# A change to a kernel

A Trainium2 kernel in raw Bass. Each change is traced through the code before it is run; then its result is given, and at the end why.

## The inputs

From the reference program:

~~~python
D_MODEL = 1024
BATCH = 1
SEQ = 256
DEPTH = 1
N_HEADS = 8
HEAD_DIM = 64
N_KV = 2
GQA = N_HEADS // N_KV
CMP_BLOCK = 32
CMP_STRIDE = 16
SLC_BLOCK = 64
N_SLC = 16
WINDOW = 512
Q_BLOCK = 128
SLC_Q_BLOCK = 64
FORCE_SCORE = 1e4
SCALE = 1.0 / math.sqrt(HEAD_DIM)
CONV_WIDTH = D_MODEL
CONV_K = 3
D_FF = 4 * D_MODEL
EPS = 1e-6
NEG_INF = -1e30
QW = N_HEADS * HEAD_DIM
KVW = N_KV * HEAD_DIM
SPLITS = (QW, KVW, KVW, KVW, KVW, KVW, KVW, 3 * N_HEADS,
          CONV_WIDTH, CONV_WIDTH, CONV_WIDTH, D_MODEL, D_MODEL)
PROJ_WIDTH = sum(SPLITS)
SPLIT_POINTS = tuple(int(v) for v in np.cumsum(SPLITS)[:-1])
N_MEM = 256
CONV_CH = D_MODEL
CONV_WIDTH_2 = 31
HEAD_DIM_2 = D_MODEL // N_HEADS
ATTN_W = N_HEADS * HEAD_DIM_2
IDX_HEADS = 8
IDX_DIM = 64
TOPK_MAX = 256
X_HEADS = 4
X_HEAD_DIM = 128
X_W = X_HEADS * X_HEAD_DIM
D_FF_2 = 4 * D_MODEL
IN_SIZES = (CONV_CH, CONV_CH, ATTN_W, ATTN_W, ATTN_W, IDX_HEADS * IDX_DIM, IDX_DIM, IDX_HEADS, D_MODEL, D_MODEL)
def setup_inputs(seed=0):
    out = dict(first_inputs(seed))
    for name, value in second_inputs(seed + 1).items():
        if name != "x":
            out[name + "_2"] = value
    return out
def setup_inputs(seed=0):
    import zlib
    import numpy as np
    out = dict(_drawn_inputs(seed))
    spreads = {}
    factors = {'q_norm_g': 3.203,
     'k_norm_g': 3.974,
     'cmp_pos_k': 8.0,
     'norm_mix_g_2': 5.628,
     'b_gate_2': 8.0,
     'conv_b_2': 6.58,
     'conv_ln_g_2': 8.0,
     'conv_ln_b_2': 8.0,
     'norm_x_g_2': 8.0,
     'norm_mem_g_2': 8.0,
     'norm_ffn_g_2': 11.317,
     'norm_final_g_2': 8.061}
    for name, (base, spread) in spreads.items():
        noise = np.random.default_rng([zlib.crc32(name.encode()), seed]).standard_normal(out[name].shape)
        drawn = base * np.exp(spread * noise) if base else spread * noise
        out[name] = __import__('jax').numpy.asarray(drawn.astype(out[name].dtype))
    for name, factor in factors.items():
        out[name] = (out[name] * factor).astype(out[name].dtype)
    return out
~~~

## The kernel

This version passes the check below. Parts that the changes do not touch are left out, as marked.

~~~python
from contextlib import ExitStack
import numpy as np
import concourse.bass as bass
from concourse import mybir
F32 = mybir.dt.float32
F32R = mybir.dt.float32r
ALU = mybir.AluOpType
ACT = mybir.ActivationFunctionType
AX = mybir.AxisListType
P = 128
D = 1024
UC = 1024
NRAW = 5
NW = 5
EPS = 1e-6
# ... lines 16 to 19 left out
                  ("lng", 8), ("lnb", 8), ("normx", 8), ("normmem", 8), ("normffn", 8), ("qg", 1), ("kg", 3),
                  ("posk", 16), ("posv", 16)):
    PRM[_name] = _n
    _n += _w
NPRM = _n
CS = {"ident": 0, "ones": 128, "dist": 256, "causal": 640, "mhalf": 1024, "end": 1025}
C2 = {"cbias": 0, "cmask": 480, "end": 960}
SEG = ((0, 128), (128, 384))
# ... lines 28 to 33 stand in the diff
def build(nc, A, out):
    ctx = ExitStack()
    with ctx:
        def sb(name, cols, dt=F32):
            return ctx.enter_context(nc.sbuf_tensor(name, [P, cols], dt))
        def sem(name):
            return ctx.enter_context(nc.semaphore(name))
        raw = [sb(f"raw{i}", UC) for i in range(NRAW)]
# ... lines 42 to 44 left out
        ZT = sb("ZT", 8 * 512, F32R)
        OT = sb("OT", 8 * 512, F32R)
        X = sb("X", 2 * D)
# ... lines 48 to 51 left out
        PB = [ctx.enter_context(nc.psum_tensor(f"pb{i}", [P, 512], F32)) for i in range(8)]
# ... lines 53 to 78 left out
        XS = work(W0 + 4096, "XS", 2048)
        MEM = work(W0 + 10480, "MEM", 2048)
        MSQ = work(W0 + 8192, "MSQ", 1024)
# ... lines 82 to 103 left out
        GF = work(W0, "GF", 1024)
# ... lines 105 to 108 left out
        def mhalf(rows, n):
            return CST[0:rows, CS["mhalf"]:CS["mhalf"] + 1].broadcast_to([rows, n])
        def prm(name, i=0, n=1, rows=P):
            return PR[0:rows, PRM[name] + i:PRM[name] + i + n]
        st_end = [0]
        def st(n):
            st_end[0] += n
# ... lines 116 to 121 stand in the diff
        SS, SA, RS = ([st(16), st(4), st(4)] for _ in range(3))
        XR = st(2)
        GG, GE = st(48), st(48)
        ggv = GG.rearrange("p (t b h) -> p t b h", t=2, b=3)
        CM, CSUM, CRI, CGI = st(16), st(16), st(16), st(16)
        KSS, KSA, KRS = st(1)[0:30, :], st(1)[0:30, :], st(1)[0:30, :]
        IM, INM, ISM, IRI, IGI = ([st(2) for _ in range(4)] for _ in range(5))
        M8 = [[st(8), st(8)] for _ in range(2)]
        WI = st(16)
        units = []
        first, count, kind = {}, {}, {}
        order = []
        def group(name, how, w, n0, n=512, kts=8, kt0=0):
            first[name], count[name], kind[name] = len(units), kts // 2, how
# ... lines 136 to 143 left out
        for nm, o in (("c0", 2328), ("x0", 3352), ("c1", 2840), ("x1", 3864), ("b0", 1304), ("b1", 1816)):
# ... lines 145 to 171 left out
        first["b2_ki"], count["b2_ki"], kind["b2_ki"] = len(units), 1, "one"
# ... lines 173 to 203 left out
        tile_at, out_at, bank_of, bank_free = {}, {}, {}, {}
        n_tile, n_out, begin, left = 0, {"a": 0, "d": 0}, 0, [None] * 4
        for name in order:
            end = (unit_done, first[name] + count[name])
# ... lines 208 to 229 left out
        bg_in, gf_in, stored = sem("gate_bias_landed"), sem("final_gain_landed"), sem("stored")
        end_tile, end_x, end_g = sem("end_tile"), sem("end_x"), sem("end_gained")
        end_out = [sem("end_left"), sem("end_right")]
        xr_made = sem("cross_scale_made")
        squares, summed, factor, scaled = sem("squares_summed"), sem("mean_made"), sem("factor_made"), sem("rows_scaled")
# ... lines 235 to 259 left out
        right, h_sq, h_hi, h_lo = sem("right_half_copied"), sem("h_squared"), sem("h_hi_made"), sem("h_lo_made")
# ... lines 261 to 274 left out
        def sync_program(e):
            xv = A["x"].rearrange("o (t p) d -> p (o t) d", p=P)
            memv = A["mem_2"].rearrange("o (t p) d -> p (o t) d", p=P)
            outv = out.rearrange("o (t p) d -> p (o t) d", p=P)
            def load(u):
                parts, nk, n = units[u]
                view = raw[u % NRAW][:, 0:nk * n].rearrange("p (k n) -> p k n", k=nk)
                for src, c0, w in parts:
                    e.dma_start(view[:, :, c0:c0 + w], src).then_inc(raw_in[u % NRAW], 16)
            for t in range(2):
                e.dma_start(X[:, t * D:t * D + D], xv[:, t, :]).then_inc(x_in[t], 16)
# ... lines 286 to 292 left out
            b1, b2, f2 = first["b1_c0"], first["b2_cg0"], first["f2_up0"]
            for u in range(NRAW, NU):
# ... lines 295 to 298 left out
                if u == b1 + 46:
                    e.wait_ge(pv_done, 16)
                    for t in range(2):
                        e.dma_start(MEM[:, t * D:t * D + D], memv[:, t, :]).then_inc(mem_in[t], 16)
                for k, (at, name) in enumerate(((48, "b2_q1"), (58, "b2_gc0"), (62, "b2_gc1"), (66, "b2_ga0"))):
                    if u == b2 + at:
                        e.wait_ge(*out_at[name, 3 if k == 0 else 1])
                        src = A["b_gate_2"][:, 512 * k:512 * k + 512].broadcast_to([P, 512])
                        e.dma_start(BG[:, :], src).then_inc(bg_in, 16)
                if u == f2 + 24:
                    e.wait_ge(xv_done, 4)
                    e.dma_start(GF[:, :], A["norm_final_g_2"].broadcast_to([P, D])).then_inc(gf_in, 16)
# ... lines 311 to 321 stand in the diff
            def turn(o, s):
                n = s.shape[0]
                return e.transpose(o, s, ident[0:n, 0:n])
            def weights(u):
                _, nk, n = units[u]
                e.wait_ge(*((lo, u + 1) if u else (first_k, 2)))
                return (whi[u % NW][:, 0:nk * n].rearrange("p (k n) -> p k n", k=nk),
                        wlo[u % NW][:, 0:nk * n].rearrange("p (k n) -> p k n", k=nk))
# ... lines 330 to 332 left out
            def rows(name, T, ready, *sides):
                last = count[name] - 1
                for q in range(count[name]):
                    u = first[name] + q
                    n = units[u][2]
                    h, l = weights(u)
                    for t, k in ([(t, k) for t in range(2) for k in range(2)] if q == last else
# ... lines 340 to 347 left out
                        o = PB[bank_of[name, t]][:, 0:n]
                        a = kt * 512 + t * P
                        mm(o, T[:, a:a + P], h[:, k, :], kt == 0, False)
                        mm(o, T[:, a:a + P], l[:, k, :], False, False)
                        i = mm(o, T[:, a + 256:a + 256 + P], h[:, k, :], False, q == last and k == 1)
# ... lines 353 to 358 left out
            def cols_pair(name, T, ready, *sides):
                last = count[name] - 1
                for q in range(count[name]):
                    u = first[name] + q
                    h, l = weights(u)
                    for f in range(4):
                        o = PB[bank_of[name, f]]
                        if q == 0:
                            wait_bank(name, f)
                        for k in range(2):
# ... lines 369 to 371 left out
                            mm(o[:, :], h[:, k, f * P:f * P + P], T[:, kt * 512:kt * 512 + 512], kt == 0, False)
                            i = mm(o[:, 0:256], l[:, k, f * P:f * P + P], T[:, kt * 512:kt * 512 + 256],
# ... lines 374 to 380 left out
            def cols(name, T, ready, *sides):
                last = count[name] - 1
                for q in range(count[name] if name != "xq" else 2):
                    u = first[name] + q
                    h, l = weights(u)
                    for f in range(4):
                        o = PB[bank_of[name, f]][:, 0:256]
                        if q == 0:
                            wait_bank(name, f)
                        for k in range(2):
# ... lines 391 to 394 left out
                            mm(o, h[:, k, f * P:f * P + P], T[:, a:a + 256], kt == 0, False)
                            mm(o, h[:, k, f * P:f * P + P], T[:, a + 256:a + 512], False, False)
                            i = mm(o, l[:, k, f * P:f * P + P], T[:, a:a + 256], False, q == last and k == 1)
# ... lines 398 to 483 left out
            def attention1():
                for s in range(STEPS1):
# ... lines 486 to 507 left out
                    if s == 7:
                        e.wait_ge(kct_out, 1)
                        e.wait_ge(qk_out, 4)
                        for t in range(2):
                            for f in range(4):
                                for p in range(2):
                                    r = slice(64 * p, 64 * p + 64)
                                    a = 256 * t + 30 * f
                                    i = mm(PB[7 - p][:, a:a + 30], TT[r, TQ + f, t * P:t * P + P], KCT[r, :],
# ... lines 517 to 528 left out
                    if s in pair_of:
# ... lines 530 to 534 left out
                        for p in range(2):
                            r = slice(64 * p, 64 * p + 64)
                            mm(PB[4 + p][:, 0:128], TT[r, TQ + f, 0:128], TT[r, k, 0:128], True, False)
                        for p in range(2):
                            r = slice(64 * p, 64 * p + 64)
                            mm(PB[4 + p][:, 128:384], TT[r, TQ + f, 128:256], TT[r, k, 0:256], False,
# ... lines 541 to 550 left out
                    if s - 6 in pair_of:
# ... lines 552 to 559 left out
                        for p in range(2):
                            mm(PB[7][64 * p:64 * p + 64, 0:256], QKV[:, 0, v0:v0 + 64], PT[(2 * n + p) % 4][:, 0:256],
                               b == 0, False)
                        for p in range(2):
                            mm(PB[7][64 * p:64 * p + 64, 128:256], QKV[:, 1, v0:v0 + 64],
                               PT[(2 * n + p) % 4][:, 256:384], False, False).then_inc(pv_done, 1)
                        if b == 1:
                            for p in range(2):
                                i = mm(PB[7][64 * p:64 * p + 64, 0:256], KC[0:30, 64:128], PTC[:, 2 * f + p, :],
# ... lines 569 to 571 left out
            def down(tag, c, free):
                for i in range(2):
                    for n in range(2):
                        u = first[f"{tag}_dn{c}_{i}"] + n
                        h, l = weights(u)
                        for k in range(2):
                            kt = 2 * n + k
                            if i == 0:
                                e.wait_ge(h_lo, (32 if tag == "f2" else 0) + 4 * c + kt + 1)
                            for t in range(2):
                                if c == 0 and kt == 0 and free:
                                    e.wait_ge(*free(2 * i + t))
                                o = PB[4 + 2 * i + t][:, :]
                                a = (4 * (c % 2) + kt) * 512 + t * P
                                mm(o, ZT[:, a:a + P], h[:, k, :], c == 0 and kt == 0, False)
                                mm(o, ZT[:, a:a + P], l[:, k, :], False, False)
                                m = mm(o, ZT[:, a + 256:a + 256 + P], h[:, k, :], False, c == 7 and kt == 3)
                                if k == 1 and t == 1:
                                    m.then_inc(unit_done, 1)
# ... lines 591 to 609 stand in the diff
                        cols_pair(f"{tag}_up{c}", XT, t_ready(s), side)
                    if c == 8 and tag == "f2":
                        down_end()
                    elif c:
                        down(tag, c - 1, lambda j: (t_lo, t_at[s, j]))
            def conv_taps():
                for _ in range(10):
                    yield
                for f in range(PE_CONV, 8):
                    e.wait_ge(*out_at[f"b2_ca{f // 4}", f % 4])
                    for k in range(31):
                        n = 31 * (f - PE_CONV) + k
                        e.wait_ge(dg_made, n + 1)
                        mm(PB[f][:, 0:256], DG[:, P * (n % 4):P * (n % 4) + P], U2[:, f, k:k + 256], k == 0,
# ... lines 624 to 626 left out
            def attention2():
                for s in range(45):
# ... lines 629 to 633 left out
                    if s < 8 and s % 2 == 1:
# ... lines 635 to 639 left out
                        halves = [(p, slice(64 * p, 64 * p + 64), (KW, KI)[p][64 * p:64 * p + 64, :]) for p in range(2)]
                        for p, r, k in halves:
                            mm(PB[4 + p][:, 0:128], QI[r, s // 2, 0:128], k[:, 0:128], True, False)
                        for p, r, k in halves:
                            mm(PB[4 + p][:, 128:384], QI[r, s // 2, 128:256], k[:, 0:256], False,
                               True).then_inc(ix_done, 1)
                    h = (s - 24) // 2
                    if s % 2 == 0 and 0 <= h < 8:
                        e.wait_ge(*out_at[f"b2_q{h // 4}", h % 4])
                        e.wait_ge(sc_biased, 16 + h)
                        mm(PB[4][:, 0:128], QT2[:, h, 0:128], KT2[:, h, 0:128], True, False)
                        mm(PB[4][:, 128:384], QT2[:, h, 128:256], KT2[:, h, 0:256], False, True).then_inc(sc_done, 1)
# ... lines 652 to 659 left out
                    if s % 2 == 1 and 0 <= h < 8:
# ... lines 661 to 664 left out
                        mm(o[:, 0:256], V2[:, 0, h * P:h * P + P], PT[h % 4][:, 0:256], True, False)
                        mm(o[:, 128:256], V2[:, 1, h * P:h * P + P], PT[h % 4][:, 256:384], False,
                           True).then_inc(pv_done, 1)
                    yield
            def conv_norm():
                yield
                e.wait_ge(ln_tiles, 1)
                mm(PB[7][:, 0:256], ones, LNS[:, 0, :], True, True).then_inc(ln_sum, 1)
# ... lines 673 to 676 left out
                mm(PB[6][:, 0:256], ones, LNS[:, 1, :], True, True).then_inc(ln_sqs, 1)
                yield
            def busy(n):
                for _ in range(n):
                    mm(PB[3][:, 0:256], DG[:, 0:128], DG[:, 0:256], True, True)
# ... lines 682 to 684 left out
            for t in range(2):
                e.wait_ge(x_in[t], 16)
                for j in range(4):
                    for k in range(2):
                        c = t * D + (2 * j + k) * P
                        i = turn(PB[4 + j][:, k * 256 + t * P:k * 256 + t * P + P], X[:, c:c + P])
# ... lines 691 to 795 left out
        def scalar_program(e):
            n_act = [0]
            def step(i):
                i.then_inc(act_step, 1)
                n_act[0] += 1
            def copy(o, i, scale=1.0):
                return e.activation(o, i, ACT.Copy, scale=scale)
            made = [0]
            def make_hi():
# ... lines 805 to 813 left out
                copy(whi[u % NW][:, 0:c], raw[u % NRAW][:, 0:c]).then_inc(hi, 1)
# ... lines 815 to 826 left out
            def copy_col(name, f, dst):
                e.wait_ge(*tile_at[name, f])
                copy(dst, PB[bank_of[name, f]][:, 0:256]).then_inc(out_a, 1)
# ... lines 830 to 832 left out
            def copy_out(name, t, dst, scale=1.0):
                e.wait_ge(*tile_at[name, t])
                copy(dst, PB[bank_of[name, t]][:, 0:units[first[name]][2]], scale).then_inc(out_a, 1)
            def norm_square(n, src, i, t, dump=None):
                a = t * D + 512 * i
                e.activation(in_xs(i, t) if dump is None else dump, src[:, a:a + 512], ACT.Square,
                             accum_out=NS[n][t, i]).then_inc(squares, 1)
            def in_xs(i, t):
                return XS[:, t * D + 512 * i:t * D + 512 * i + 512]
            def make_t_hi(s, j, T):
# ... lines 843 to 848 left out
                else:
                    d = T[:, 2 * j * 512:(2 * j + 2) * 512].rearrange("p (k h n) -> p k h n", k=2, h=2)
                    copy(d[:, :, 0, :], PB[4 + j][:, :].rearrange("p (k n) -> p k n", k=2)).then_inc(t_hi, 1)
# ... lines 852 to 921 left out
            def sigmoid(G, ready):
                for t in range(2):
                    e.wait_ge(*ready(t))
                    e.activation(G[:, t * D:t * D + D], G[:, t * D:t * D + D], ACT.Sigmoid).then_inc(gate, 1)
            def gates1():
                yield
                for t in range(2):
                    e.wait_ge(*out_at["b1_ga1", t])
                    e.activation(GA[:, t * D:t * D + D], GA[:, t * D:t * D + D], ACT.Sigmoid).then_inc(gate, 1)
                    yield
                for t in range(2):
                    e.wait_ge(*out_at["b1_gb0", t])
                    e.activation(GB[:, t * D:t * D + 512], GB[:, t * D:t * D + 512], ACT.Sigmoid).then_inc(gate, 1)
                yield
            def head_squares(n):
                c0, nh, a = ((0, 8, 0), (768, 2, 1024), (1024, 2, 1280))[n]
                e.wait_ge(*out_at[("b1_q", "b1_kv", "b1_w")[n], 1])
                q = SQ[:, a:a + 128 * nh].rearrange("p (t n) -> p t n", t=2)
                e.activation(q, QKV[:, :, c0:c0 + 64 * nh], ACT.Square).then_inc(q_sq, 1)
            def attention1():
# ... lines 942 to 945 left out
                for s in range(STEPS1):
# ... lines 947 to 953 left out
                    if s == 5:
# ... lines 955 to 957 left out
                        e.activation(KCN[0:30, 0:64], KC[0:30, 0:64], ACT.Square, accum_out=KSS).then_inc(kc_out, 1)
                    if s == 7:
                        e.wait_ge(kc_t, 1)
                        copy(KCT[:, :], PB[7][:, 0:30], prm("kg")).then_inc(kct_out, 1)
# ... lines 962 to 964 left out
                    if 13 <= s < 17:
                        f = s - 13
                        e.wait_ge(pc_t, f + 1)
                        copy(PTC[:, 2 * f:2 * f + 2, :].rearrange("p h n -> p (h n)"), PB[7][0:30, :]).then_inc(pc_out, 1)
# ... lines 969 to 994 left out
            def copy_p(j, base):
# ... lines 996 to 998 left out
                copy(PT[j % 4][:, :], PB[5 if base else 6][:, 0:384]).then_inc(pt_out, 1)
            def make_o_hi(p, bank, done):
                e.wait_ge(*done)
                copy(OT[:, p * 512:p * 512 + 256], PB[bank][:, 0:256]).then_inc(o_hi, 1)
            def make_z_hi(i):
                for f in range(4):
                    ft = 4 * i + f
                    e.wait_ge(*out_at[f"b1_b{i}", f])
                    copy(ZT[:, ft * 512:ft * 512 + 256], UU[i][:, f, 2:258]).then_inc(z_hi, 1)
                    yield
            def up_out(tag, c):
                name = f"{tag}_up{c}"
                n = (32 if tag == "f2" else 0) + 4 * c
                def copy_right(f):
# ... lines 1013 to 1017 left out
                    copy(RT[:, m % 2, :], PB[bank_of[name, f]][:, 256:512]).then_inc(right, 1)
                def make_h_hi(f):
                    a = (4 * (c % 2) + f) * 512
                    e.wait_ge(h_sq, n + f + 1)
                    if f == 0 and c >= 2:
                        e.wait_ge(unit_done, first[f"{tag}_dn{c - 2}_1"] + 2)
                    copy(ZT[:, a:a + 256], HF[:, f, :]).then_inc(h_hi, 1)
# ... lines 1025 to 1037 left out
            def attention2():
                for s in range(45):
                    if s == 1:
                        e.wait_ge(wi_t, 1)
                        copy(WI, PB[5][:, 0:16], 8.0 ** -0.5).then_inc(wi_out, 1)
# ... lines 1043 to 1069 left out
            def conv_norm():
# ... lines 1071 to 1073 left out
                copy(LNM[:, :], PB[7][:, 0:256], 1.0 / D).then_inc(ln_mu, 1)
                yield
                e.wait_ge(ln_sub, 1)
                e.activation(LNQ, YC, ACT.Square).then_inc(ln_sq, 1)
# ... lines 1078 to 1084 left out
                for f in range(8):
# ... lines 1086 to 1088 left out
                    copy(ZT[:, f * 512:f * 512 + 256], YC[:, f, :]).then_inc(z_hi, 1)
                    if f % 2:
                        yield
            def conv_gate(i):
                for f in range(4):
# ... lines 1094 to 1096 left out
                    e.activation(GS[:, f, :], PB[bank_of[f"b2_cg{i}", f]][:, 0:256], ACT.Sigmoid).then_inc(out_a, 1)
# ... lines 1098 to 1103 left out
            for k in range(2):
                e.wait_ge(raw_in[0] if k else first_in, 16)
                copy(whi[0][:, 512 * k:512 * k + 512], raw[0][:, 512 * k:512 * k + 512]).then_inc(
# ... lines 1107 to 1133 left out
            for nm, G in (("ga", GA), ("gb", GB)):
                for i in range(2):
# ... lines 1136 to 1138 left out
                    for t in range(2):
                        g = G[:, t * D + 512 * i:t * D + 512 * i + 512]
                        if nm == "gb" and i:
                            e.wait_ge(*tile_at["b1_gb1", t])
                            e.activation(g, PB[bank_of["b1_gb1", t]][:, :], ACT.Sigmoid).then_inc(out_a, 1)
# ... lines 1144 to 1149 left out
            for i in range(2):
                for t in range(2):
                    e.wait_ge(mem_in[t], 16)
                    norm_square(N_MEM, MEM, i, t, MSQ[:, 512 * i:512 * i + 512] if t == 0 else None)
# ... lines 1154 to 1158 left out
            for i in range(2):
                for t in range(2):
                    e.wait_ge(*out_at[f"f1_dn7_{i}", t])
                    norm_square(N_MIX, X, i, t)
# ... lines 1163 to 1176 left out
            copy(KW[0:72, :], PB[bank_of["b2_ki", 0]][0:72, 0:256]).then_inc(out_a, 1)
# ... lines 1178 to 1215 left out
            def cross_exp(h):
                e.wait_ge(xs_neg, h + 1)
                for t in range(2):
                    i = e.activation(S5[:, h, 256 * t:256 * t + 256], PB[4 + h][:, 256 * t:256 * t + 256], ACT.Exp,
                                     bias=INM[h][:, t:t + 1], scale=XR[:, t:t + 1], accum_out=ISM[h][:, t:t + 1])
                i.then_inc(xs_exp, 1)
            def cross_copy(h):
                e.wait_ge(xp_t, h + 1)
                copy(P5[:, h, :], PB[h][:, :]).then_inc(xp_out, 1)
# ... lines 1225 to 1228 left out
            cross_copy(0)
            cross_exp(3)
            for h in range(1, 4):
                cross_copy(h)
            for h in range(4):
                make_o_hi(h, 4 + h, (xv_done, h + 1))
            run("xo0")
# ... lines 1236 to 1248 stand in the diff
                i.then_inc(dve_step, 1)
                n_dve[0] += 1
            def after_step():
                e.wait_ge(dve_step, n_dve[0])
            made = [0]
            def make_lo():
                u = made[0]
# ... lines 1256 to 1283 left out
            def mean(n, t, sums):
                e.wait_ge(squares, sums)
                step(e.tensor_tensor(NSUM[n][t], NS[n][t, 0], NS[n][t, 1], ALU.add))
                after_step()
                e.tensor_scalar(NMEAN[n][t], NSUM[n][t], 1.0 / D, EPS, ALU.mult, ALU.add).then_inc(summed, 1)
            def norm_rows(n, src, dst):
                for t in range(2):
                    mean(n, t, 4 * n + (2 + 2 * t if n == N_X else 3 + t))
                for i in range(2):
                    for t in range(2):
                        if i == 0:
                            e.wait_ge(factor, 2 * POW[n] + t + 1)
                        c = slice(t * D + 512 * i, t * D + 512 * i + 512)
                        e.tensor_scalar(dst[:, c], src[:, c], NR[n][t], None, ALU.mult).then_inc(scaled, 1)
            def norm_squared_factor(n):
                for t in range(2):
                    e.wait_ge(squares, 4 * n + 3 + t)
                    step(e.tensor_tensor(NSUM[n][t], NS[n][t, 0], NS[n][t, 1], ALU.add))
                    after_step()
                    step(e.tensor_scalar(NMEAN[n][t], NSUM[n][t], 1.0 / D, EPS, ALU.mult, ALU.add))
                    after_step()
                    step(e.reciprocal(NR[n][t], NMEAN[n][t]))
                after_step()
            def make_t_lo(s, j, T):
                e.wait_ge(t_hi, t_at[s, j])
                if s in GAIN:
                    for k in range(2):
                        a = (2 * j + k) * 512
                        e.scalar_tensor_tensor(
                            out=T[:, a + 256:a + 512], in0=PB[4 + j][:, k * 256:k * 256 + 256],
                            scalar=prm(GAIN[s], 2 * j + k), in1=T[:, a:a + 256].bitcast(F32), op0=ALU.mult,
# ... lines 1315 to 1379 left out
            def biased(j, base):
# ... lines 1381 to 1385 left out
                e.scalar_tensor_tensor(out=SM[b][:, :], in0=PB[4 if base else 4 + j % 2][:, 0:384], scalar=pre,
                                       in1=distb if base == 0 else SC[:, :], op0=ALU.mult,
                                       op1=ALU.add).then_inc(sc_biased, 1)
# ... lines 1389 to 1393 left out
                e.tensor_scalar(INM[b], IM[b], -post, None, ALU.mult).then_inc(sc_max, 1)
            def factors(j, base):
# ... lines 1396 to 1399 left out
                else:
                    step(e.reciprocal(IRI[b], ISM[b]))
                    after_step()
                    e.tensor_tensor(IGI[b], IRI[b], ggv[:, :, 1 + head_of(j)[1], head_of(j)[0]], ALU.mult).then_inc(sc_ri, 1)
# ... lines 1404 to 1407 left out
            def head_mean(n):
# ... lines 1409 to 1413 left out
                e.tensor_scalar(SA[n], SS[n], 1.0 / 64, EPS, ALU.mult, ALU.add).then_inc(q_mean, 1)
            def head_scale(n):
                c0, nh = ((0, 8), (768, 2), (1024, 2))[n]
                e.wait_ge(q_rs, n + 1)
                for t in range(2):
                    v = QKV[:, t, c0:c0 + 64 * nh].rearrange("p (h d) -> p h d", d=64)
                    r = RS[n][:, t * nh:t * nh + nh].unsqueeze(2)
                    if n:
                        a = 256 + 256 * n
                        e.tensor_tensor(KD[:, t, a:a + 256].rearrange("p (h q d) -> p h q d", q=2, d=64),
                                        v.unsqueeze(2).broadcast_to([P, 2, 2, 64]),
                                        r.unsqueeze(3).broadcast_to([P, 2, 2, 64]), ALU.mult).then_inc(q_scaled, 1)
                    else:
                        e.tensor_tensor(v, v, r.broadcast_to([P, nh, 64]), ALU.mult).then_inc(q_scaled, 1)
            def attention1():
# ... lines 1429 to 1432 left out
                for s in range(STEPS1):
# ... lines 1434 to 1447 left out
                    if s == 5:
                        e.wait_ge(kc_out, 1)
                        e.tensor_scalar(KSA, KSS, 1.0 / 64, EPS, ALU.mult, ALU.add).then_inc(kc_mean, 1)
                    if s == 6:
                        e.wait_ge(kc_rs, 1)
                        e.tensor_scalar(KCN[0:30, :].rearrange("p (q d) -> p q d", q=2),
                                        KC[0:30, 0:64].unsqueeze(1).broadcast_to([30, 2, 64]), KRS, None,
                                        ALU.mult).then_inc(kc_scaled, 1)
# ... lines 1456 to 1471 left out
                    if s == 10:
# ... lines 1473 to 1485 left out
                        e.tensor_tensor(pcv, pcv, along(CGI), ALU.mult).then_inc(cs_p, 1)
# ... lines 1487 to 1511 left out
            def col_product(name, f, dst, other):
                e.wait_ge(*tile_at[name, f])
                e.tensor_tensor(dst, PB[bank_of[name, f]][:, 0:256], other, ALU.mult).then_inc(out_d, 1)
            def make_z_lo(i, f):
                ft = 4 * i + f
                e.wait_ge(z_hi, ft + 1)
                e.tensor_tensor(ZT[:, ft * 512 + 256:ft * 512 + 512], UU[i][:, f, 2:258],
                                ZT[:, ft * 512:ft * 512 + 256].bitcast(F32), ALU.subtract).then_inc(z_lo, 1)
            def times(name, G, i, ready):
                for t in range(2):
# ... lines 1522 to 1524 left out
                    e.tensor_tensor(g, PB[bank_of[name, t]][:, :], g, ALU.mult).then_inc(out_d, 1)
            def plus(name, G, i, other):
                for t in range(2):
                    a = t * D + 512 * i
                    e.wait_ge(*out_at[name, t])
                    e.tensor_tensor(G[:, a:a + 512], G[:, a:a + 512], other[:, a:a + 512], ALU.add).then_inc(mixed, 1)
            def add_x(name, i):
                for t in range(2):
                    m = X[:, t * D + 512 * i:t * D + 512 * i + 512]
                    e.wait_ge(*tile_at[name, t])
                    e.tensor_tensor(m, m, PB[bank_of[name, t]][:, :], ALU.add).then_inc(out_d, 1)
            def add_x_scaled(name, i, n, t):
                m = X[:, t * D + 512 * i:t * D + 512 * i + 512]
                return e.scalar_tensor_tensor(out=m, in0=PB[bank_of[name, t]][:, :], scalar=NR[n][t], in1=m,
                                              op0=ALU.mult, op1=ALU.add)
            def gate_made(n):
                return lambda t: (gate, n + t + 1)
            def up_out(tag, c):
                name = f"{tag}_up{c}"
                n = (32 if tag == "f2" else 0) + 4 * c
                def make_h_lo(f):
                    a = (4 * (c % 2) + f) * 512
                    e.wait_ge(h_hi, n + f + 1)
                    e.tensor_tensor(ZT[:, a + 256:a + 512], HF[:, f, :], ZT[:, a:a + 256].bitcast(F32),
                                    ALU.subtract).then_inc(h_lo, 1)
                for f in range(4):
                    m = n + f
                    if m >= 4:
                        e.wait_ge(h_lo, m - 3)
                    e.wait_ge(right, m + 1)
                    e.tensor_tensor(HF[:, f, :], PB[bank_of[name, f]][:, 0:256], RT[:, m % 2, :],
                                    ALU.add).then_inc(out_d, 1)
                    e.wait_ge(*out_at[name, f])
                    e.scalar_tensor_tensor(out=HF[:, f, :], in0=HF[:, f, :], scalar=0.0, in1=HF[:, f, :],
                                           op0=ALU.max, op1=ALU.mult).then_inc(h_sq, 1)
# ... lines 1560 to 1572 left out
            def attention2():
                for s in range(45):
                    for h in (s - 3, s - 2) if s % 2 == 1 and 3 <= s < 10 else ():
# ... lines 1576 to 1578 left out
                        for t, (c0, c1) in enumerate(SEG):
                            if h:
                                e.wait_ge(ix_sum, 2 * h - 1 + t)
                            e.scalar_tensor_tensor(out=SC[:, c0:c1], in0=SM[h % 4][:, c0:c1],
                                                   scalar=WI[:, 8 * t + h:8 * t + h + 1],
                                                   in1=(SC if h else causal)[:, c0:c1], op0=ALU.mult,
                                                   op1=ALU.add).then_inc(ix_sum, 1)
# ... lines 1586 to 1598 left out
                    if s == 18:
# ... lines 1600 to 1602 left out
                        e.tensor_tensor(SC[:, :], SC[:, :], causal, ALU.add).then_inc(sel_made, 1)
# ... lines 1604 to 1636 left out
            def conv_out(f):
                e.wait_ge(cv_done, 31 * (f - PE_CONV) + 31)
                e.tensor_scalar(YC[:, f, :], PB[f][:, 0:256], prm("convb2", f), None, ALU.add).then_inc(cv_out, 1)
            def conv_norm():
# ... lines 1641 to 1643 left out
                e.tensor_reduce(LNS[:, 0, :], YC.rearrange("p f n -> p n f"), AX.X, ALU.add).then_inc(ln_tiles, 1)
# ... lines 1645 to 1652 left out
                e.tensor_reduce(LNS[:, 1, :], LNQ.rearrange("p f n -> p n f"), AX.X, ALU.add).then_inc(ln_tiles, 1)
# ... lines 1654 to 1656 left out
                e.tensor_scalar(LNV[:, 0:256], PB[6][:, 0:256], 1.0 / D, EPS, ALU.mult, ALU.add).then_inc(ln_var, 1)
# ... lines 1658 to 1661 left out
                e.tensor_tensor(YC, YC, LNV[:, 256:512].unsqueeze(1).broadcast_to([P, 8, 256]),
                                ALU.mult).then_inc(ln_norm, 1)
                yield
                for f in range(8):
                    e.wait_ge(z_hi, 8 + f + 1)
                    e.tensor_tensor(ZT[:, f * 512 + 256:f * 512 + 512], YC[:, f, :],
                                    ZT[:, f * 512:f * 512 + 256].bitcast(F32), ALU.subtract).then_inc(z_lo, 1)
                    if f % 2:
                        yield
            def gate_out(k, name, G, i):
                for t in range(2):
                    e.wait_ge(*tile_at[name, t])
                    e.wait_ge(bg_in, 16 * k + 16)
                    e.tensor_tensor(G[:, t * D + 512 * i:t * D + 512 * i + 512], PB[bank_of[name, t]][:, :], BG[:, :],
                                    ALU.add).then_inc(out_d, 1)
# ... lines 1677 to 1742 left out
            for i in range(2):
                for t in range(2):
                    e.wait_ge(*tile_at[f"f1_dn7_{i}", t])
                    add_x_scaled(f"f1_dn7_{i}", i, N_2, t).then_inc(out_d, 1)
            norm_rows(N_MIX, X, XS)
# ... lines 1748 to 1751 left out
            step(e.memset(U2[:, :, 0:30], 0.0))
# ... lines 1753 to 1789 left out
            def cross_query(f):
                e.wait_ge(*tile_at["xq", f])
                e.tensor_copy(QX[:, f, :], PB[bank_of["xq", f]][:, 0:256]).then_inc(out_d, 1)
            def cross_max(h):
                e.wait_ge(xs_done, h + 1)
                step(e.tensor_reduce(IM[h], PB[4 + h][:, :].rearrange("p (t n) -> p t n", t=2), AX.X, ALU.max))
                after_step()
                e.scalar_tensor_tensor(out=INM[h], in0=IM[h], scalar=-1.0, in1=XR, op0=ALU.mult,
                                       op1=ALU.mult).then_inc(xs_neg, 1)
            def cross_scale(h):
                e.wait_ge(xs_exp, h + 1)
                step(e.reciprocal(IRI[h], ISM[h]))
                after_step()
                for t in range(2):
                    s = S5[:, h, 256 * t:256 * t + 256]
                    i = e.tensor_scalar(s, s, IRI[h][:, t:t + 1], None, ALU.mult)
# ... lines 1806 to 1823 left out
            cross_scale(3)
            for h in range(4):
                make_o_lo(h, 12 + h, 4 + h)
            run("xo0")
            add_x("xo0", 0)
            side = turn_ffn()
            run("xo1", side)
# ... lines 1831 to 1852 stand in the diff
                return e.tensor_tensor(dst, src, mhalf(rows, n), ALU.pow)
            def norm(n):
                for t in range(2):
                    e.wait_ge(summed, 2 * POW[n] + t + 1)
                    power(NR[n][t], NMEAN[n][t], P, 1).then_inc(factor, 1)
            norm(N_X)
            for n, w in enumerate((16, 4, 4)):
# ... lines 1860 to 1869 left out
            for n in (N_MEM, N_MIX, N_XA, N_END):
# ... lines 1871 to 1887 left out
def constants():
# ... lines 1889 to 1893 left out
    for c0, t, n in ((0, 0, 128), (128, 1, 256)):
        d = (q + P * t - k[:, :n]).astype(np.float32)
        c[:, CS["dist"] + c0:CS["dist"] + c0 + n] = np.where(d >= 0, -d, -1e33)
        c[:, CS["causal"] + c0:CS["causal"] + c0 + n] = np.where(d >= 0, 0, NEG)
# ... lines 1898 to 1909 left out
def kernel(**inputs):
    import concourse.bacc as bacc
    from concourse.bass_utils import run_bass_kernel_spmd
    I = {k: np.asarray(v) for k, v in inputs.items()}
# ... lines 1914 to 1916 left out
    for name, key in (("norm1", "norm1_g"), ("norm2", "norm2_g"), ("convw", "conv_w"), ("normmix", "norm_mix_g_2"),
                      ("convw2", "conv_w_2"), ("convb2", "conv_b_2"), ("lng", "conv_ln_g_2"), ("lnb", "conv_ln_b_2"),
                      ("normx", "norm_x_g_2"), ("normmem", "norm_mem_g_2"), ("normffn", "norm_ffn_g_2")):
        v = tiles(I[key].reshape(-1, D))
# ... lines 1921 to 1929 left out
    arrays = {"params": params, "consts": c, "consts2": c2, "wcmp": wcmp, "x": I["x"], "mem_2": I["mem_2"],
              "b_gate_2": I["b_gate_2"], "norm_final_g_2": I["norm_final_g_2"].reshape(1, D)}
# ... lines 1932 to 1942 left out
~~~

## The check

Each version is built for the chip and then run in the instruction-level simulator with its race detector on. The run must end, and the outputs must be finite and agree with the reference within bounds. A version can fail by a data race, a semaphore race, a deadlock, NaN or inf, wrong values, a read of memory that it has not written, or a refusal by the build. The simulator fills memory that was never written with NaN and refuses most reads of bytes that still belong to an earlier tile.

## Change 1, to the kernel above

~~~diff
--- before.py
+++ after.py
@@ -28,6 +28,7 @@
 N_X, N_MEM, N_2, N_MIX, N_XA, N_FFN, N_END = range(7)
 T_X0, T_X, T_M1, T_MEM, T_2, T_MIX, T_M2, T_XA, T_FFN = range(9)
 POW = {n: i for i, n in enumerate((N_X, N_MEM, N_MIX, N_XA, N_END))}
+END_PARTS = (((0, 1, 0, 512), (1, 1, 512, 1024)), ((0, 2, 0, 320), (1, 2, 640, 1024), (0, 3, 320, 640)))
 SCALED = {n: i for i, n in enumerate((N_X, N_MEM, N_MIX))}
 GAIN = {T_X0: "norm1", T_X: "norm1", T_MEM: "normmem", T_2: "norm2", T_MIX: "normmix", T_XA: "normx", T_FFN: "normffn"}
 PE_CONV = 6
@@ -116,6 +117,7 @@
             assert st_end[0] <= 800
             return ST[:, st_end[0] - n:st_end[0]]
         NS = [{(t, i): st(1) for t in range(2) for i in range(2)} for _ in range(7)]
+        NLAST = st(1)
         NSUM = [[st(1) for t in range(2)] for _ in range(7)]
         NMEAN = [[st(1) for t in range(2)] for _ in range(7)]
         NR = [[st(1) for t in range(2)] for _ in range(7)]
@@ -311,11 +313,10 @@
                 e.wait_ge(lo, u - NRAW + 1)
                 load(u)
             for t in range(2):
-                for i in range(2):
-                    a = 512 * i
-                    e.wait_ge(end_out[i], t + 1)
-                    e.dma_start(outv[:, t, a:a + 512], XS[:, t * D + a:t * D + a + 512]).then_inc(stored, 16)
-            e.wait_ge(stored, 64)
+                for i, n, a, b in END_PARTS[t]:
+                    e.wait_ge(end_out[i], n)
+                    e.dma_start(outv[:, t, a:b], XS[:, t * D + a:t * D + b]).then_inc(stored, 16)
+            e.wait_ge(stored, 80)
         def tensor_program(e):
             def mm(o, l, r, start, stop):
                 return e.matmul(o, l, r, start=start, stop=stop, skip_group_check=True)
@@ -591,19 +592,18 @@
                                 elif c == 7 and kt == 3:
                                     m.then_inc(tile_done, 1)
             def down_end():
-                for t in range(2):
-                    for i in range(2):
-                        for n in range(2):
-                            h, l = weights(first[f"f2_dn7_{i}"] + n)
-                            for k in range(2):
-                                kt = 2 * n + k
-                                if t == 0 and i == 0:
-                                    e.wait_ge(h_lo, 60 + kt + 1)
-                                o, a = PB[4 + 2 * i + t][:, :], (4 + kt) * 512 + t * P
-                                mm(o, ZT[:, a:a + P], h[:, k, :], False, False)
-                                mm(o, ZT[:, a:a + P], l[:, k, :], False, False)
-                                m = mm(o, ZT[:, a + 256:a + 256 + P], h[:, k, :], False, kt == 3)
-                        m.then_inc(end_tile, 1)
+                for t, i, c0, c1 in ((0, 0, 0, 512), (0, 1, 0, 512), (1, 0, 0, 512), (1, 1, 0, 256), (1, 1, 256, 512)):
+                    for n in range(2):
+                        h, l = weights(first[f"f2_dn7_{i}"] + n)
+                        for k in range(2):
+                            kt = 2 * n + k
+                            if t == 0 and i == 0:
+                                e.wait_ge(h_lo, 60 + kt + 1)
+                            o, a = PB[4 + 2 * i + t][:, c0:c1], (4 + kt) * 512 + t * P
+                            mm(o, ZT[:, a:a + P], h[:, k, c0:c1], False, False)
+                            mm(o, ZT[:, a:a + P], l[:, k, c0:c1], False, False)
+                            m = mm(o, ZT[:, a + 256:a + 256 + P], h[:, k, c0:c1], False, kt == 3)
+                    m.then_inc(end_tile, 1)
             def ffn(tag, s, side):
                 for c in range(9):
                     if c < 8:
@@ -1236,13 +1236,23 @@
             side = turn_ffn()
             run("xo1", side)
             ffn("f2", side)
-            for t in range(2):
-                for i in range(2):
-                    e.wait_ge(end_x, 2 * t + i + 1)
-                    norm_square(N_END, X, i, t, MSQ[:, 512 * i:512 * i + 512])
+            def end_scale(t):
                 e.wait_ge(end_g, t + 1)
                 e.wait_ge(factor, 2 * POW[N_END] + t + 1)
-                copy(XS[:, t * D + 512:t * D + D], XS[:, t * D + 512:t * D + D], NR[N_END][t]).then_inc(end_out[1], 1)
+                (i, n, a, b), = (p for p in END_PARTS[t] if p[0] == 1)
+                copy(XS[:, t * D + a:t * D + b], XS[:, t * D + a:t * D + b], NR[N_END][t]).then_inc(end_out[1], 1)
+            for i in range(2):
+                e.wait_ge(end_x, i + 1)
+                norm_square(N_END, X, i, 0, MSQ[:, 512 * i:512 * i + 512])
+            end_scale(0)
+            e.wait_ge(end_x, 3)
+            norm_square(N_END, X, 0, 1, MSQ[:, 0:512])
+            for j, acc in ((0, NS[N_END][1, 1]), (1, NLAST)):
+                a = D + 512 + 256 * j
+                e.wait_ge(end_x, 4 + j)
+                e.activation(MSQ[:, 512 + 256 * j:768 + 256 * j], X[:, a:a + 256], ACT.Square,
+                             accum_out=acc).then_inc(squares, 1)
+            end_scale(1)
         def vector_program(e):
             n_dve = [0]
             def step(i):
@@ -1831,22 +1841,41 @@
             add_x("xo1", 1)
             ffn("f2", side)
             e.wait_ge(gf_in, 16)
-            for t in range(2):
-                for i in range(2):
-                    e.wait_ge(end_tile, 2 * t + i + 1)
-                    add_x_scaled(f"f2_dn7_{i}", i, N_FFN, t).then_inc(end_x, 1)
-                for i in range(2):
-                    a = t * D + 512 * i
-                    e.wait_ge(end_x, 2 * t + i + 1)
-                    m = e.tensor_tensor(XS[:, a:a + 512], X[:, a:a + 512], GF[:, 512 * i:512 * i + 512], ALU.mult)
-                    if i:
-                        m.then_inc(end_g, 1)
-                    else:
-                        step(m)
-                mean(N_END, t, 4 * N_END + 2 + 2 * t)
+            def end_add(n, t, a, b):
+                c, i = slice(t * D + a, t * D + b), a // 512
+                e.wait_ge(end_tile, n)
+                e.scalar_tensor_tensor(out=X[:, c], in0=PB[bank_of[f"f2_dn7_{i}", t]][:, a - 512 * i:b - 512 * i],
+                                       scalar=NR[N_FFN][t], in1=X[:, c], op0=ALU.mult, op1=ALU.add).then_inc(end_x, 1)
+            def end_gain(n, t, a, b):
+                c = slice(t * D + a, t * D + b)
+                e.wait_ge(end_x, n)
+                return e.scalar_tensor_tensor(out=XS[:, c], in0=X[:, c], scalar=float(D) ** 0.5, in1=GF[:, a:b],
+                                              op0=ALU.mult, op1=ALU.mult)
+            def end_out_rows(t):
                 e.wait_ge(factor, 2 * POW[N_END] + t + 1)
-                h = XS[:, t * D:t * D + 512]
-                e.tensor_scalar(h, h, NR[N_END][t], None, ALU.mult).then_inc(end_out[0], 1)
+                for i, n, a, b in END_PARTS[t]:
+                    if i == 0:
+                        h = XS[:, t * D + a:t * D + b]
+                        e.tensor_scalar(h, h, NR[N_END][t], None, ALU.mult).then_inc(end_out[0], 1)
+            end_add(1, 0, 0, 512)
+            end_add(2, 0, 512, 1024)
+            step(end_gain(1, 0, 0, 512))
+            end_gain(2, 0, 512, 1024).then_inc(end_g, 1)
+            e.wait_ge(squares, 4 * N_END + 2)
+            e.tensor_scalar(NMEAN[N_END][0], NS[N_END][0, 0], NS[N_END][0, 1], D * EPS, ALU.add, ALU.add).then_inc(summed, 1)
+            end_out_rows(0)
+            end_add(3, 1, 0, 512)
+            step(end_gain(3, 1, 0, 512))
+            end_add(4, 1, 512, 768)
+            step(end_gain(4, 1, 512, 768))
+            end_add(5, 1, 768, 1024)
+            e.wait_ge(squares, 4 * N_END + 4)
+            step(e.tensor_tensor(NSUM[N_END][1], NS[N_END][1, 0], NS[N_END][1, 1], ALU.add))
+            end_gain(5, 1, 768, 1024).then_inc(end_g, 1)
+            after_step()
+            e.wait_ge(squares, 4 * N_END + 5)
+            e.tensor_scalar(NMEAN[N_END][1], NSUM[N_END][1], NLAST, D * EPS, ALU.add, ALU.add).then_inc(summed, 1)
+            end_out_rows(1)
         def pool_program(e):
             e.wait_ge(cst_in, 16)
             def power(dst, src, rows, n):
~~~

### Trace

1. The diff, in order.
 - `END_PARTS` is added: row tile 0 has two parts, row tile 1 has three, each `(i, n, a, b)`.
 - `NLAST = st(1)` is one new fp32 column of `ST`.
 - The sync program stores by parts and waits `stored` at 80 instead of 64.
 - `down_end` splits its fourth tile (t=1, i=1) into columns 0:256 and 256:512, with an `end_tile` increment after each.
 - The scalar tail gains `end_scale`, splits the last square and adds one `squares` increment.
 - The vector tail gains `end_add`, `end_gain` and `end_out_rows`, replaces `mean`, and folds sqrt(D) into the gain.

2. Space for `NLAST`. The printed `st` calls sum to 71 for the norm statistics with `NLAST`, then 72, 2, 96, 64, 3, 40, 32 and 16, which is 396 columns against the assert of 800. Every column is fp32, so a shift of 4 bytes keeps element alignment.

3. Stores. Tile 0 covers 0:512 and 512:1024. Tile 1 covers 0:320, 640:1024 and 320:640, hence all 1024 columns once. Five DMAs at 16 give 80, equal to the wait. `end_out[0]` is raised by the vector engine three times (values 1, 2, 3) and `end_out[1]` by the scalar engine twice. The waits are 1, 1, 2, 2, 3, each met by one increment in engine order.

4. `squares` counts. Six earlier norms give 24, `4 * N_END`. Tile 0 raises it to 26, matching `4 * N_END + 2`. Tile 1 raises it to 27 (columns 0:512), 28 (512:768, into `NS[N_END][1, 1]`) and 29 (768:1024, into `NLAST`). The vector waits 28 before adding the first two and 29 before reading `NLAST`. No later wait uses `squares` in the printed tail. The counts agree.

5. `end_x` counts. The five `end_add` calls raise it to 1 through 5. The scalar engine waits 1, 2, 3, 4, 5 and reads exactly the columns added by each. For tile 1 the `MSQ` destinations are 0:512, 512:768 and 768:1024, all inside its 1024 columns.

6. Values. `NMEAN` is now sum + D·EPS, that is D·(mean + EPS). Its power −0.5 is the old factor divided by sqrt(1024) = 32. The gain multiplies by `float(D) ** 0.5` = 32, so the product is unchanged. `tensor_scalar` takes a `[P, 1]` fp32 pointer and an immediate, which the Trainium skill's VectorE page allows.

7. Does `end_out_rows(0)` read `XS` 0:512 before `step(end_gain(1, 0, 0, 512))` has landed, now that no `after_step` stands between? The vector's `NMEAN` instruction raises `summed` after the gain in the vector's strict FIFO. The pool waits for `summed` at 9, then raises `factor` to 9, and the vector waits for `factor` at 9. The path through the pool orders the read after the gain.

8. Tile 1 rows. `XS` 512:768 is written under `dve_step`, while the scalar reads 640:1024 after `end_g` 2, raised by `end_gain(5, ...)`, a later instruction of the same FIFO engine. The passing code hands over the same way in `cross_exp`, where one increment on the last of two activations covers both. The factor path of step 7 also runs through a later vector instruction. The vector's own 320:640 read follows `after_step()`, which covers gains 3 and 4 and the `NSUM` addition. The scalar's 640:1024 and the vector's 0:640 do not overlap.

9. `down_end` accumulation. The list visits bank `4 + 2 * i + t`: bank 4, bank 6, bank 5, then bank 7 columns 0:256, then bank 7 columns 256:512. All matmuls have start False, so no written bits are cleared. Both halves apply the same four `kt` steps to their own columns, and `weights` names the last four units, whose slots (`u % 5`) are distinct. The sums are right.

10. The `end_tile` increments are 1 (bank 4), 2 (bank 6), 3 (bank 5), 4 (bank 7, left half) and 5 (bank 7, right half). In the old order each increment closed a whole bank, so while the vector read bank 4 the PE wrote bank 6, and so on. The fourth increment now leaves bank 7 still in use.

11. Who reads bank 7 after `end_tile` 4? `end_add(4, 1, 512, 768)` waits only `e.wait_ge(end_tile, 4)`. Its operand is `PB[bank_of["f2_dn7_1", 1]][:, 0:256]`. `bank_of` is filled in unprinted lines, but `down_end` hard-codes this tile into `PB[7]`, and the values are right only if `bank_of` names that bank. The read covers all 128 partitions.

12. What does the PE do meanwhile? Right after the matmul that raised `end_tile` to 4 come 12 matmuls into `PB[7][:, 256:512]`, over the same 128 partitions. Their only waits are `weights(...)` on `lo`, already met. No wait on `end_x` or anything else that the vector raises at or after that read precedes them. Nothing orders the vector's read against these writes. The bytes are disjoint, but the bank and all four quadrants are shared.

13. Does disjointness of columns close it? The Trainium skill's PSUM page says it does not: TensorE writing and VectorE reading one bank × quadrant at once raises a collision error even at disjoint columns, and the guard must be by bank. Could timing keep them apart? After `end_tile` 3 the vector has one addition and one gain of 512 columns. By the 0.96 GHz rate that is roughly 1.1 µs plus fixed cost, while the PE needs 12 matmuls of 256 columns before `end_tile` 4. The vector is then waiting or nearly ready while the second set of 12 runs, so an overlap is expected.

14. The last addition, `end_add(5, ...)`, waits for 5, after which the PE has no further matmuls, so it is clean. `end_add(1)` to `end_add(3)` read banks 4, 6 and 5 after those banks are finished.

15. Weighing. Counts, coverage, values and same-engine handovers close. What remains is the read of bank 7 columns 0:256 by `end_add(4, ...)` beside the PE's writes to columns 256:512 of that bank, with no ordering edge. The forecast is a PSUM bank conflict reported by the race detector; the remaining doubt is whether it judges PSUM by bank or by byte.

Verdict before the run: it fails with a data race (chance of passing: 23 in 100).

### Result

The version failed with a data race.

~~~text
PsumBankConflict: PSUM bank conflict (core 0): DVE READ(pb7) and the earlier PE WRITE(pb7) both use PSUM bank 7, partitions 0-31, and nothing orders them: the earlier instruction is PE instruction #5241 and engine DVE is only synchronized with PE instructions through #5229.
Prior Instruction I-7248 :  PE Matmult out=[dt.float32@pb7_set+256:[[512, 128], [1, 256]]] in=[dt.float32r@whi0_set+768:[[1024, 128], [1, 256]], dt.float32r@ZT_set+3968:[[4096, 128], [1, 128]]] start_tensor_calc=False stop_tensor_calc=True tile_size=(128, 128) tile_position=(0, 0)  update:S[end_tile]++1
Current Instruction I-11712 : DVE TensorScalarPtr wait:S[end_tile]>=4 out=[dt.float32@X_set+1536:[[2048, 128], [1, 256]]] in=[dt.float32@pb7_set:[[512, 128], [1, 256]], dt.float32@ST_set+68:[[800, 128], [1, 1]], dt.float32@X_set+1536:[[2048, 128], [1, 256]]] op0=AluOpType.mult reverse0=False op1=AluOpType.add reverse1=False apply_transpose=False is_tensor_scalar_addr=False is_scalar_tensor_tensor=True is_tensor_tensor_scan=False negate_second_output=False  update:S[end_x]++1
~~~

## Trying a fix

Steps 11 to 13 found this fault: I-11712 is `end_add(4, 1, 512, 768)`, and PE #5229 its `end_tile` 4. PE #5241, the twelfth matmul after it, writes pb7+256 and raises 5. The left half's read must wait for 5.

~~~diff
--- before.py
+++ after.py
@@ -1867,5 +1867,5 @@
             end_add(3, 1, 0, 512)
             step(end_gain(3, 1, 0, 512))
-            end_add(4, 1, 512, 768)
+            end_add(5, 1, 512, 768)
             step(end_gain(4, 1, 512, 768))
             end_add(5, 1, 768, 1024)
~~~

At `end_tile` 5 the last matmul into bank 7 has completed, so both half additions follow every PE write there. The first argument is only the wait: `end_x` still counts 1 to 5 in order, and the PE waits for neither addition, so no deadlock arises. The split additions, squares and stores stay. The remaining risk is a hidden second fault, chiefly in the hand-over of `XS` through `factor`, which looks ordered. Chance of passing: 89 in 100.

The patched version passed the check.

The run confirms that waiting for `end_tile` 5 orders the left half's read after every write to bank 7, so the patch cures the fault; it was not run on a chip. It gives up the overlap of that addition with the fifth trip. "must wait for 5" is too strong: a wait for `end_x` 4 before the fifth trip's first matmul would also order the pair.

## Why change 1 failed

The rule is the Trainium skill's PSUM page's: a TensorE write and a VectorE read of one bank and quadrant collide when they run at the same time, even on disjoint columns, so such a pair needs an order. Before the change each `end_tile` increment closed a whole bank and no later matmul wrote it. On a chip the page gives a collision error and mostly wrong read data whenever the two overlap; nothing in the failing version prevents that.

The trace in hindsight. The forecast was right. Step 12 decided it: its count of 12 matmuls fits the gap in the message, and step 13 named the governing rule. Its "the guard must be by bank" is stricter than the page, which guards by bank and quadrant and calls the bank alone the simple version. Step 13's "an overlap is expected" remains a guess: its estimate starts from "one addition and one gain" and leaves out tile 0 work, such as `end_out_rows(0)`, that may still be queued. The message reports missing order, not measured overlap. Step 9's "distinct" weight slots rest on left-out unit lines. Steps 7 and 8 lean on queue order for completion; the patched version kept those handovers and passed in the simulator. The failing run settles step 11's doubt about `bank_of`, since the read operand is `pb7_set`, and step 15's doubt about whether the checker judges by bank or by byte.

To carry over. When two engines use one PSUM bank and quadrant, as when a tile's last matmuls are split by columns so that another engine can start early, check that something orders the read and every later matmul into that bank and quadrant; disjoint columns do not separate them.
